# A change to a kernel

A Trainium2 kernel in Tile for eight cores. Each change is traced through the code before it is run; then its result is given, and at the end why.

## The inputs

From the reference program:

~~~python
D_MODEL = 2048
BATCH = 1
SEQ = 256
DEPTH = 1
HEAD_DIM = 64
N_MIX_HEADS = D_MODEL // HEAD_DIM
A_HEADS = 3 * N_MIX_HEADS // 8
B_GROUPS = N_MIX_HEADS // 4
C_HEADS = N_MIX_HEADS - A_HEADS - B_GROUPS
A_WIDTH = A_HEADS * HEAD_DIM
B_WIDTH = B_GROUPS * HEAD_DIM
C_WIDTH = C_HEADS * HEAD_DIM
D_MIX = A_WIDTH + B_WIDTH + C_WIDTH
DILATED_PATTERNS = ((128, 1), (512, 4), (2048, 16))
BLOCK = 128
REL_BUCKETS = 32
REL_MAX_DISTANCE = 2048
CHUNK = 128
W_LORA = 64
A_LORA = 64
G_LORA = 256
C_LORA = W_LORA + A_LORA + G_LORA
C_IN_COLS = 3 * C_WIDTH + C_LORA
RWKV_GN_EPS = 64e-5
MEM_TOKENS = 256
MEM_HEADS = 4
MEM_HEAD_DIM = 128
MEM_INNER = MEM_HEADS * MEM_HEAD_DIM
D_FF = 5632
CONV_WIDTH = 3
IN_COLS = 3 * A_WIDTH + 2 * B_WIDTH + C_IN_COLS
NORM_EPS = 1e-6
NEG_INF = -1e30
kernel_name = 'hybrid_dilated_sgu_rwkv7_block'
~~~

The reference program's inputs, by name, type and shape, before any split over the cores:

~~~text
x: bfloat16 [1, 256, 2048]
mem: bfloat16 [1, 256, 2048]
rel_bias_table: bfloat16 [32, 12]
sandwich_gains: bfloat16 [1, 6, 2048]
mem_src_gain: bfloat16 [1, 2048]
w_in: bfloat16 [1, 2048, 6016]
w_out: bfloat16 [1, 2048, 2048]
attn_out_gain: bfloat16 [1, 768]
sgu_norm_gain: bfloat16 [1, 512]
sgu_w: bfloat16 [1, 8, 128, 128]
sgu_b: bfloat16 [1, 8, 128]
sgu_out_gain: bfloat16 [1, 512]
rwkv_mu: bfloat16 [1, 2688]
rwkv_w0: bfloat16 [1, 768]
rwkv_w_up: bfloat16 [1, 64, 768]
rwkv_a0: bfloat16 [1, 768]
rwkv_a_up: bfloat16 [1, 64, 768]
rwkv_g_up: bfloat16 [1, 256, 768]
rwkv_k_k: bfloat16 [1, 768]
rwkv_k_a: bfloat16 [1, 768]
rwkv_r_k: bfloat16 [1, 12, 64]
rwkv_ln_gain: bfloat16 [1, 768]
rwkv_ln_bias: bfloat16 [1, 768]
mem_wq: bfloat16 [1, 2048, 512]
mem_wkv: bfloat16 [1, 2048, 1024]
mem_wo: bfloat16 [1, 512, 2048]
ffn_w_up: bfloat16 [1, 2048, 11264]
ffn_conv_w: bfloat16 [1, 3, 11264]
ffn_conv_b: bfloat16 [1, 11264]
ffn_w_down: bfloat16 [1, 5632, 2048]
~~~

## The kernel

This version passes the check below. Parts that the changes do not touch are left out, as marked.

~~~python
import numpy as np
import ml_dtypes
import concourse.bass as bass
import concourse.tile as tile
from concourse import mybir
BF = mybir.dt.bfloat16
F32 = mybir.dt.float32
OP = mybir.AluOpType
AF = mybir.ActivationFunctionType
AX = mybir.AxisListType
ALL = ("core_a", "core_b", "hbm")
AW, BW, CW = 768, 512, 768
ZB = 3 * AW
ZC = ZB + 2 * BW
ZL = ZC + 3 * CW
FF = 5632
def input_shard_spec():
    return {
        "sgu_w": (None, ALL, None, None),
        "sgu_b": (None, ALL, None),
        "sgu_norm_gain": (None, ALL),
        "sgu_out_gain": (None, ALL),
        "w_out": (None, None, ALL),
        "mem_wq": (None, ALL, None),
        "mem_wo": (None, None, ALL),
        "ffn_w_down": (None, None, ALL),
    }
def _bucket(d):
    me = 16
    d = np.maximum(d, 0)
    scaled = np.log(np.maximum(d, 1) / me) / np.log(2048 / me)
    large = np.minimum(me + (scaled * (32 - me)).astype(np.int32), 31)
    return np.where(d < me, d, large).astype(np.int32)
def _consts():
    bf = ml_dtypes.bfloat16
    p = np.arange(128)[:, None]
    f = np.arange(128)[None, :]
    ident = (p == f).astype(np.float32)
    flip = (p + f == 127).astype(np.float32)
    j = np.arange(256)[None, :]
    d = 128 + p - j
    n = ((d >= 0) & (d <= 128)).astype(int) + ((d >= 0) & (d % 4 == 0)) + ((d >= 0) & (d % 16 == 0))
    L = np.where(n > 0, np.log(np.maximum(n, 1)), -1e30).astype(np.float32)
    Lhi = L.astype(bf).astype(np.float32)
    Llo = np.where(n > 0, L - Lhi, 0.0)
    oh = np.zeros((128, 384), np.float32)
    m = np.arange(384)
    dd = 255 - m
    b = _bucket(dd)
    for i in range(384):
        if dd[i] >= 0:
            oh[b[i], i] = 1.0
    blk = ((p // 64) == (f // 64)).astype(np.float32)
    cen = ident - blk / 64.0
    sL = (f < p).astype(np.float32)
    sU = (p < f).astype(np.float32)
    iU = (p <= f).astype(np.float32)
    return np.concatenate([flip, Lhi, Llo, oh, blk, cen, sL, sU, iU], axis=1).astype(bf), ident.astype(bf)
def _coefs():
    co = np.zeros((8, 5, 128), np.float32)
    for c in range(8):
        for i in range(48):
            ch = 48 * c + i
            if ch < 64:
                co[c, 0:4, i] = (-1.0, 2.0, 2.0, 0.0)
            elif ch < 128:
                co[c, 0:4, i] = (0.0, 0.0, 0.0, 1.0)
            else:
                co[c, 0:4, i] = (0.0, 1.0, 1.0, 0.0)
        co[c, 4] = 1.0
        if c % 2 == 0:
            co[c, 4, 64:] = 0.5
        else:
            co[c, 4, :64] = 0.5
    return co.astype(ml_dtypes.bfloat16)
def kernel(tc, ins, outs):
    nc = tc.nc
    G = [list(range(8))]
    cbig, cid = _consts()
    h_cb = nc.inline_tensor(cbig, name="k_cbig")
    h_id = nc.inline_tensor(cid, name="k_ident")
    h_co = nc.inline_tensor(_coefs(), name="k_coef")
    PE, V, S, P = nc.tensor, nc.vector, nc.scalar, nc.gpsimd
    out = outs[0]
    NLN = "natural_log_exp_and_others"
    import contextlib
    ET = mybir.EngineType
    ORDER = "cppcccccccmcmmmmmmmmmcmmbcmmbmmbambcbmbmammcmabbcbmcbmcmctctbctbcamcccbtmcbbcatabacccmccccbcsmacbbbbcccacabmacacacmccccccscccamcaamaaacaaaaccccccammcsacmscmcmcccaacaascacccmcaaccscacamaabcamcccmcmsacacamacccabsbacmcmccmacmbamsccsccaaaasacmccbmaacbwmcccbccbmcwwsmccwmcscbcwwcccwcacmcmccsccmbcwcccccccccccmmwcmccccycwywyyy"
    with (
        tc.sbuf_pool(name="sb", bufs=1) as sb,
        tc.psum_pool(name="ps", bufs=2) as pp,
        tc.psum_pool(name="p1", bufs=1) as pq,
        tc.tile_pool(name="dr", bufs=1, space=bass.MemoryType.DRAM) as dr,
    ):
        cur = [sb]
        def T(shape, dt, name):
            return cur[0].tile(shape, dt, name=name, tag=name)
        def Q(shape, dt, name):
            return sb.tile(shape, dt, name=name, tag=name)
        def PS(tag, dt=F32):
            return (pq if tag in "OM" else pp).tile([128, 512 if dt == F32 else 1024], dt, name="ps" + tag, tag="ps" + tag)
        mm = PE.matmul
        S.preload_act_table_set(NLN)
        d_x = [T([128, 8, 256], BF, f"d_x{j}") for j in range(2)]
        d_act = [T([128, 8, 256], BF, f"d_act{i}") for i in range(6)]
        d_bs = T([128, 8, 4], F32, "d_bs")
        d_ab = T([8, 512], BF, "d_ab")
        d_s1 = T([8, 256], BF, "d_s1")
        d_s2 = T([128, 8, 4], F32, "d_s2")
        d_s3 = T([8, 256], BF, "d_s3")
        d_s4 = T([8, 256], BF, "d_s4")
        d_s5 = [T([128, 8, 1], F32, f"d_s5{t}") for t in range(2)]
        shared = [*d_x, *d_act, d_bs, d_ab, d_s1, d_s2, d_s3, d_s4, *d_s5]
        def halves(t, lo):
            return t[:, 4 * lo:4 * lo + 4, :].rearrange("p r (a f) -> p (r a) f", a=2)
        d_lo = d_act[0][0:48]
        d_A = d_act[1][:]
        d_B = d_act[2][64:128]
        d_C = [halves(d_act[3], c) for c in range(2)]
        d_q1, d_q2 = halves(d_act[4], 0), halves(d_act[4], 1)
        d_o = halves(d_act[5], 0)
        d_out = [d_act[t][:] for t in range(2)]
        NX = 26
        cc_cm = tc.collective(replica_groups=G, shared_outs=[t[:] for t in shared], sems=NX)
        cc = cc_cm.__enter__()
        free_sems = list(cc.sems)
        def xch(dst_ap, src_ap, pattern, a2a=False):
            kw = {"rearrange": pattern} if a2a else {"repeat": pattern}
            s = free_sems.pop(0)
            inc = cc.remote_dma_broadcast_einops(dst_ap, src_ap, remote_sem=s, **kw)
            cc.wait_inc(s, inc, acquire=[dst_ap])
        AG = "R p f -> S p R f"
        A2A = "R p S f -> S p R f"
        ROWS = "R p f -> S (R p) f"
        pid = nc.partition_id()
        hoff = (pid + pid // 2) * 64
        hd = pid // 2
        ident = Q([128, 128], BF, "ident")
        pT1 = Q([128, 32], F32, "pT1")
        pT2 = Q([128, 80], F32, "pT2")
        xT = Q([128, 2, 256], F32, "xT")
        KT = Q([128, 256], BF, "KT")
        Vm = Q([128, 2, 128], BF, "Vm")
        woA, woAo, woC, woCo = (Q([128, 4, 256], BF, n) for n in ("woA", "woAo", "woC", "woCo"))
        woB = Q([128, 8, 256], BF, "woB")
        wqa = Q([128, 2, 512], BF, "wqa")
        wqb = Q([128, 2, 512], BF, "wqb")
        wo = Q([128, 4, 256], BF, "wo")
        g5 = Q([128, 256], BF, "g5")
        ones = Q([128, 128], BF, "ones")
        eps6 = Q([128, 1], F32, "eps6")
        lnh = Q([128, 1], F32, "lnh")
        pSa = Q([128, 256], F32, "pSa")
        st2 = Q([128, 8, 4], F32, "st2")
        scol = Q([128, 2, 4], BF, "scol")
        g34 = Q([128, 2, 1], F32, "g34")
        rab = Q([128, 512], F32, "rab")
        ep_cm = tc.sbuf_pool(name="early", bufs=1)
        cur[0] = ep_cm.__enter__()
        x_nat = T([128, 2, 2048], BF, "nat")
        wl = T([128, 16, 48], BF, "wl")
        lw = T([48, 10, 128], BF, "lw")
        wk, wr, wv = (T([128, 16, 128], BF, n) for n in ("wk", "wr", "wv"))
        wB = T([128, 16, 2, 64], BF, "wB")
        waq, wak, wav = (T([128, 16, 128], BF, n) for n in ("waq", "wak", "wav"))
        prm0 = T([32, 128], BF, "prm0")
        prm1 = T([16, 128], BF, "prm1")
        prm2 = T([80, 128], BF, "prm2")
        P.memset(lw[:], 0.0)
        V.memset(prm1[:], 0.0)
        V.memset(prm2[:], 0.0)
        V.memset(ones[:], 1.0)
        zer = T([128, 128], BF, "zer")
        V.memset(zer[:], 0.0)
        onesf = T([128, 256], F32, "onesf")
        V.memset(onesf[:], 1.0)
        V.memset(eps6[:], 1e-6)
        V.memset(lnh[:], float(-0.5 * np.log(128.0)))
        epsg = T([128, 1], F32, "epsg")
        V.memset(epsg[:], 64e-5)
        b12 = T([128, 1], F32, "b12")
        V.memset(b12[:], float(12 * np.log(2.0)))
        V.memset(scol[:], 0.0)
        S.dma_start(out=ident[:], in_=h_id[:, :])
        S.dma_start(out=prm0[0:16], in_=ins["sandwich_gains"][0, 0, :].rearrange("(k p) -> k p", p=128))
        xr = ins["x"][0].rearrange("(t p) d -> p t d", p=128)
        for q in range(4):
            for t in range(2):
                nc.sync.dma_start(out=x_nat[:, t, q * 512:(q + 1) * 512], in_=xr[:, t, q * 512:(q + 1) * 512])
        w_in_k = ins["w_in"][0].rearrange("(k p) c -> p k c", p=128)
        nc.sync.dma_start(out=wl[:], in_=w_in_k[:, :, bass.ds(pid * 48 + ZL, 48)])
        def row(tile_, r, ap, n=1, w=128, c0=0, eng=None):
            (eng or P).dma_start(out=tile_[r:r + n, c0:c0 + w], in_=ap)
        def vec(nm, o, w=128):
            return ins[nm][0, bass.ds(o, w)].rearrange("(o p) -> o p", o=1)
        row(prm0, 16, ins["mem_src_gain"][0, :].rearrange("(k p) -> k p", p=128), n=16)
        row(prm1, 10, vec("rwkv_mu", pid * 48 + 3 * CW, 48), w=48)
        row(prm1, 11, h_co[bass.ds(pid, 1), :, :].rearrange("o p f -> (o p) f"), n=5)
        row(prm1, 0, vec("rwkv_w0", hoff))
        row(prm1, 1, vec("rwkv_a0", hoff))
        row(prm1, 2, vec("rwkv_k_k", hoff))
        row(prm1, 3, vec("rwkv_k_a", hoff))
        row(prm1, 4, ins["rwkv_mu"][0, 0:3 * CW].rearrange("(s q) -> s q", s=3)[:, bass.ds(hoff, 128)], n=3)
        row(prm1, 7, vec("rwkv_ln_gain", hoff))
        row(prm1, 8, vec("rwkv_ln_bias", hoff))
        row(prm1, 9, ins["rwkv_r_k"][0].rearrange("h d -> (h d)")[bass.ds(hoff, 128)].rearrange("(o p) -> o p", o=1))
        for j in range(2):
            row(prm2, 16 + 5 * j, ins["sandwich_gains"][0, 0:5, bass.ds(pid * 256 + 128 * j, 128)], n=5)
        row(prm2, 26, vec("attn_out_gain", hoff))
        row(prm2, 27, ins["sgu_norm_gain"][0, :].rearrange("(o p) -> o p", o=1), w=64, c0=64)
        row(prm2, 28, ins["sgu_out_gain"][0, :].rearrange("(o p) -> o p", o=1), w=64, c0=64)
        for u in range(2):
            off = pid * 704 + u * FF
            for jj in range(3):
                row(prm2, 29 + 15 * u + 5 * jj, ins["ffn_conv_w"][0, jj, bass.ds(off, 640)].rearrange("(t p) -> t p", p=128), n=5)
            row(prm2, 59, ins["ffn_conv_w"][0, :, bass.ds(off + 640, 64)], n=3, w=64, c0=64 * u)
            row(prm2, 62 + 5 * u, vec("ffn_conv_b", off, 640).rearrange("o (t p) -> (o t) p", p=128), n=5)
            row(prm2, 72, vec("ffn_conv_b", off + 640, 64), w=64, c0=64 * u)
        def load_cols(dst, src_k, col, width, nk=4):
            for k in range(0, 16, nk):
                nc.sync.dma_start(out=dst[:, k:k + nk, :], in_=src_k[:, k:k + nk, bass.ds(col, width)])
        sp = nc.sync
        def act(*a, **k):
            return S.activation(*a, **k)
        def rstd(dst, src, n, eps):
            act(dst, src, AF.Ln, bias=eps, scale=1.0 / n)
            return act(dst, dst, AF.Exp, scale=-0.5)
        def sigm(t):
            act(t, t, AF.Exp, scale=-1.0)
            act(t, t, AF.Ln, bias=1.0)
            act(t, t, AF.Exp, scale=-1.0)
        g0f = T([128, 16], F32, "g0f")
        gmf = T([128, 16], F32, "gmf")
        pt = PS("A", BF)
        PE.transpose(pt[:, 0:16], prm0[0:16], ident[0:16, 0:16])
        V.tensor_copy(g0f[:], pt[:, 0:16])
        identf = Q([128, 128], F32, "identf")
        V.tensor_copy(identf[:], ident[:])
        def load_T(nat, gf, hT, q, tag, on_act):
            pt = PS(tag, BF)
            pv = pt[:].rearrange("p (k t c) -> p k t c", k=4, t=2)
            for t in range(2):
                for k in range(4):
                    kk = 4 * q + k
                    PE.transpose(pv[:, k, t, :], nat[:, t, kk * 128:(kk + 1) * 128], ident[:])
            if on_act:
                for k in range(4):
                    kk = 4 * q + k
                    act(hT[:, kk, :], pt[:, k * 256:(k + 1) * 256], AF.Copy, scale=gf[:, kk:kk + 1])
            else:
                V.tensor_tensor(hT[:, 4 * q:4 * q + 4, :], pt[:].rearrange("p (k c) -> p k c", k=4),
                                gf[:, 4 * q:4 * q + 4].unsqueeze(2).broadcast_to([128, 4, 256]), OP.mult)
        jv = T([128, 512], BF, "jv")
        js_ = T([128, 512], BF, "js")
        def sq_act(nat, t, q, st):
            act(js_[:], nat[:, t, q * 512:(q + 1) * 512], AF.Square, accum_out=st[:, t, q:q + 1])
        def sq_dve(nat, t, q, st):
            V.scalar_tensor_tensor(jv[:], nat[:, t, q * 512:(q + 1) * 512], 1.0, nat[:, t, q * 512:(q + 1) * 512],
                                   OP.mult, OP.mult, accum_out=st[:, t, q:q + 1])
        def row_rs(st, nm):
            rs = T([128, 2], F32, nm + "_rs")
            V.tensor_reduce(rs[:], st[:], AX.X, OP.add)
            rstd(rs[:], rs[:], 2048, eps6[:, 0:1])
            return rs
        def row_R(rs, nm, ptag):
            dg = T([128, 2, 128], F32, nm + "_dg")
            pr = PS(ptag)
            for t in range(2):
                V.tensor_scalar(dg[:, t, :], identf[:], rs[:, t:t + 1], None, OP.mult)
            for t in range(2):
                mm(pr[:, t * 128:(t + 1) * 128], onesf[:, 0:128], dg[:, t, :], start=True, stop=True)
            R0 = T([128, 256], F32, nm + "_R")
            S.copy(R0[:], pr[:, 0:256])
            return R0
        ms = tc.manual_schedule(engines={ET.SP, ET.PE, ET.DVE, ET.Activation, ET.Pool})
        ms.__enter__()
        hT = T([128, 16, 256], BF, "h_T")
        st0 = T([128, 2, 4], F32, "h_st")
        for q in range(4):
            load_T(x_nat, g0f, hT, q, "CACA"[q], q % 2 == 1)
            if q == 0:
                sq_act(x_nat, 0, 0, st0)
                sq_act(x_nat, 0, 1, st0)
            if q == 1:
                sq_dve(x_nat, 1, 0, st0)
                sq_dve(x_nat, 1, 1, st0)
        sq_act(x_nat, 0, 2, st0)
        sq_dve(x_nat, 1, 2, st0)
        sq_act(x_nat, 0, 3, st0)
        sq_dve(x_nat, 1, 3, st0)
        rs0 = row_rs(st0, "h")
        load_cols(wk, w_in_k, hoff + ZC + CW, 128)
        cb = T([128, 1664], BF, "cb")
        tabl = T([32, 2], BF, "tabl")
        sp.dma_start(out=tabl[:], in_=ins["rel_bias_table"][:, bass.ds(pid + pid // 2, 2)])
        sp.dma_start(out=cb[0:32, 640:1024], in_=h_cb[0:32, 640:1024])
        nc.sync.dma_start(out=cb[:, 1024:1664], in_=h_cb[:, 1024:1664])
        flip, Lhi, Llo, oh = cb[:, 0:128], cb[:, 128:384], cb[:, 384:640], cb[0:32, 640:1024]
        blk, cen, mLU, mI = cb[:, 1024:1152], cb[:, 1152:1280], cb[:, 1280:1536], cb[:, 1536:1664]
        load_cols(wr, w_in_k, hoff + ZC, 128)
        cs = bass.ds(hoff, 128)
        wup, aup, gup = ins["rwkv_w_up"][0], ins["rwkv_a_up"][0], ins["rwkv_g_up"][0]
        nc.sync.dma_start(out=lw[0:48, 0, :], in_=wup[0:48, cs])
        nc.sync.dma_start(out=lw[0:16, 1, :], in_=wup[48:64, cs])
        nc.sync.dma_start(out=lw[16:48, 2, :], in_=aup[0:32, cs])
        nc.sync.dma_start(out=lw[0:32, 3, :], in_=aup[32:64, cs])
        nc.sync.dma_start(out=lw[32:48, 4, :], in_=gup[0:16, cs])
        nc.sync.dma_start(out=lw[0:48, 5:10, :], in_=gup[16:256, cs].rearrange("(s p) c -> p s c", p=48))
        load_cols(wv, w_in_k, hoff + ZC + 2 * CW, 128)
        m_nat = T([128, 2, 2048], BF, "nat")
        mr = ins["mem"][0].rearrange("(t p) d -> p t d", p=128)
        for q in range(4):
            for t in range(2):
                sp.dma_start(out=m_nat[:, t, q * 512:(q + 1) * 512], in_=mr[:, t, q * 512:(q + 1) * 512])
        big, small = [], []
        def lrow(*a, **k):
            small.append(lambda: row(*a, **k))
        def lcols(dst, src_k, col, width, nk=4):
            for k in range(0, 16, nk):
                big.append(lambda k=k: sp.dma_start(out=dst[:, k:k + nk, :], in_=src_k[:, k:k + nk, bass.ds(col, width)]))
        for u in range(2):
            for k in range(0, 16, 8):
                (nc.sync.dma_start(out=wB[:, k:k + 8, u, :], in_=w_in_k[:, k:k + 8, bass.ds(pid * 64 + ZB + (1 - u) * BW, 64)]))
        load_cols(waq, w_in_k, hoff, 128)
        load_cols(wak, w_in_k, hoff + AW, 128)
        load_cols(wav, w_in_k, hoff + 2 * AW, 128)
        sp.dma_start(out=cb[:, 0:640], in_=h_cb[:, 0:640])
        wkv = ins["mem_wkv"][0].rearrange("(k p) c -> p k c", p=128)
        wmk = T([128, 16, 128], BF, "wmk")
        wmv = T([128, 16, 128], BF, "wmv")
        lcols(wmk, wkv, hd * 128, 128)
        lcols(wmv, wkv, hd * 128 + 512, 128)
        sgb = T([128, 128], BF, "sgb")
        small.insert(0, lambda: sp.dma_start(out=sgb[64:128], in_=ins["sgu_b"][0, 0, :].unsqueeze(0).broadcast_to([64, 128])))
        sgw = T([128, 128], BF, "sgw")
        small.insert(0, lambda: sp.dma_start(out=sgw[:], in_=ins["sgu_w"][0, 0]))
        while big or small:
            if big:
                big.pop(0)()
            if small:
                small.pop(0)()
        def proj(w, tag, M=128):
            ps = PS(tag)
            for k in range(16):
                mm(ps[0:M, 0:256], w(k), hT[:, k, :], start=(k == 0), stop=(k == 15))
            return ps
        pzl = proj(lambda k: wl[:, k, :], "C", 48)
        R0 = row_R(rs0, "h", "X")
        pt = PS("O", BF)
        PE.transpose(pt[:, 0:16], prm1[:], ident[0:16, 0:16])
        V.tensor_copy(pT1[:, 0:16], pt[:, 0:16])
        W0, A0, KK, KA, MUR, MUK, MUV, LNG, LNB, RK, MUL, CAL, CBE, CGA, CDE, WDT = range(16)
        def c1(i):
            return pT1[:, i:i + 1]
# ... lines 355 to 357 left out
        def HS(h):
            return slice(64 * h, 64 * h + 64)
        def c3(ap):
            return ap.rearrange("p (c t) -> p c t", c=2)
        def pg(i, j):
            return pT2[:, 16 + 5 * j + i:17 + 5 * j + i]
        def cvi(i, jj):
            if i == 10:
                return pT2[:, 59 + jj:60 + jj]
            u, t = divmod(i, 5)
            return pT2[:, 29 + 15 * u + 5 * jj + t:30 + 15 * u + 5 * jj + t]
        def cvb(i):
            return pT2[:, 72:73] if i == 10 else pT2[:, 62 + i:63 + i]
        def qpart(w, src, dst, nm, tags):
            qs = T([128, 8, 128], BF, nm)
            for h in range(4):
                pq = PS(tags[h])
                for j in range(2):
                    mm(pq[:, 0:256], w[:, j, 128 * h:128 * h + 128], src[:, j, :], start=(j == 0), stop=(j == 1))
                o_ = qs[:, 2 * h:2 * h + 2, :].rearrange("p a b -> p (a b)")
                if h % 2 == 0:
                    S.copy(o_, pq[:, 0:256])
                else:
                    V.tensor_copy(o_, pq[:, 0:256])
            xch(dst, qs[:], A2A, a2a=True)
        RbT, NR = [], []
        AR = BK = bkn = bon = glng = kp = ob = pO = zr = zv = None
        def lerp(ps, M, one_m, mu, nm):
            u = T([128, 256], F32, nm + '_u')
            V.tensor_tensor(u[0:M], ps[0:M, 0:256], R0[0:M], OP.mult)
            yield
            z = T([128, 256], F32, nm)
            act(z[0:M], u[0:M], AF.Copy, scale=pT1[0:M, one_m:one_m + 1])
            yield
            V.scalar_tensor_tensor(z[0:M, 1:256], u[0:M, 0:255], pT1[0:M, mu:mu + 1], z[0:M, 1:256], OP.mult, OP.add)
            yield
            return z
# ... lines 395 to 410 left out
        def c_stream():
# ... lines 412 to 454 left out
            for i in range(2):
                mm(pu[:, 0:256], lw[:, i, :], d_lo[:, i, :], start=i == 0, stop=i == 1)
            yield
            sw = T([128, 256], F32, 'sw')
# ... lines 459 to 463 left out
            for i in range(2):
                mm(pa[:, 0:256], lw[:, 2 + i, :], d_lo[:, 1 + i, :], start=i == 0, stop=i == 1)
            yield
            sa = T([128, 256], F32, 'sa')
# ... lines 468 to 503 left out
            AR = T([128, 2, 2, 128], BF, 'AR')
            BK = T([128, 2, 2, 128], BF, 'BK')
# ... lines 506 to 519 left out
            MM, NK = ([], [])
            for h in range(2):
# ... lines 522 to 527 left out
                M = T([128, 2, 2, 128], BF, f'MM{h}')
# ... lines 529 to 533 left out
            for h in range(2):
# ... lines 535 to 539 left out
                N = T([128, 2, 128], BF, f'NK{h}')
# ... lines 541 to 555 left out
            for lv in range(7):
                nMM = []
                if lv < 6:
                    for h in range(2):
                        M = MM[h]
# ... lines 561 to 585 left out
                MM = nMM
# ... lines 587 to 597 left out
            pAT = PS('C', BF)
            PE.transpose(pAT[:, 0:128], Apn[:], ident[:])
            yield
            ApT = T([128, 128], BF, 'ApT')
# ... lines 602 to 609 left out
            def ypart(c, U):
                pY = PS('C')
                for h in range(2):
                    mm(pY[HS(h), 0:128], vn[:, c, HS(h)], NR[h][:, c, :], start=True, stop=False, skip_group_check=True)
                yield
                if c == 1:
                    mm(pY[:, 0:128], Sbd[:], AR[:, 1, 1, :], start=False, stop=False, skip_group_check=True)
                    yield
                for h in range(2):
                    mm(pY[HS(h), 0:128], U[:, h, :], RbT[h][:, c, :], start=False, stop=True, skip_group_check=True)
                yield
                return pY
# ... lines 622 to 651 left out
        def side():
# ... lines 653 to 672 left out
            for i in range(2):
                PE.transpose(pbk[:, i * 128:(i + 1) * 128], BK[:, 0, i, :], ident[:])
            yield
            bkn = T([128, 2, 128], BF, 'bkn')
# ... lines 677 to 679 left out
            for i in range(6):
                mm(pg_[:, 0:256], lw[:, 4 + i, :], d_lo[:, 2 + i, :], start=i == 0, stop=i == 5)
            yield
            gT = T([128, 256], F32, 'gT')
# ... lines 684 to 698 left out
        def tfn():
# ... lines 700 to 706 left out
            bd = dr.tile([2, 384], BF, name='bd')
# ... lines 708 to 714 left out
        def two(ap):
            return ap.rearrange("p (j t) -> p j t", j=2)
        def bc2(ap):
            return ap.unsqueeze(1).broadcast_to([128, 2, 256])
# ... lines 719 to 742 left out
        def afn():
# ... lines 744 to 756 left out
            for t in range(2):
                for k in range(16):
                    mm(ps[:, t * 128:(t + 1) * 128], hT[:, k, t * 128:(t + 1) * 128], wav[:, k, :], start=k == 0, stop=k == 15)
            yield
            for t in range(2):
# ... lines 762 to 785 left out
            def soft(pr, den, t):
                nk = 128 * (t + 1)
                V.reciprocal(den[:], den[:])
                yield
                V.tensor_scalar(pr[:, 0:nk], pr[:, 0:nk], den[:, 0:1], None, OP.mult)
                yield
            def pvo(pr, h, t):
                nk = 128 * (t + 1)
                pt = PS('A', BF)
                for b in range(t + 1):
                    PE.transpose(pt[:, b * 128:(b + 1) * 128], pr[:, b * 128:(b + 1) * 128], ident[:])
                yield
                prT = T([128, 256], BF, f'prT{h}{t}')
                S.copy(prT[:, 0:nk], pt[:, 0:nk])
                yield
                return prT
            def pvm(prT, h, t):
                for b in range(t + 1):
                    mm(pO[HS(h), t * 128:(t + 1) * 128], va[:, b, HS(h)], prT[:, b * 128:(b + 1) * 128], start=b == 0, stop=b == t)
                yield
# ... lines 806 to 819 left out
        def bfn():
# ... lines 821 to 849 left out
            for t in range(2):
                PE.transpose(gnat[:, t, :], gel[0:64, t * 128:(t + 1) * 128], ident[0:64, 0:64])
            yield
            gn = T([128, 2, 64], F32, 'gn')
# ... lines 854 to 865 left out
            pw = PS('A', BF)
            PE.transpose(pw[:, 0:128], sgm[:], ident[:])
            yield
            sgT = T([128, 128], BF, 'sgT')
# ... lines 870 to 932 left out
        def memf():
            pt = PS('M', BF)
            PE.transpose(pt[:, 0:32], prm0[:], ident[0:32, 0:32])
            yield
            S.copy(gmf[:], pt[:, 16:32])
# ... lines 938 to 940 left out
            for q in range(4):
                pt = PS('M', BF)
                pv = pt[:].rearrange('p (k t c) -> p k t c', k=4, t=2)
                for t in range(2):
                    for k in range(4):
                        PE.transpose(pv[:, k, t, :], m_nat[:, t, (4 * q + k) * 128:(4 * q + k + 1) * 128], ident[:])
                yield
                V.tensor_tensor(mT[:, 4 * q:4 * q + 2, :], pt[:, 0:512].rearrange('p (k c) -> p k c', k=2), gmf[:, 4 * q:4 * q + 2].unsqueeze(2).broadcast_to([128, 2, 256]), OP.mult)
# ... lines 949 to 976 left out
            for j in range(2):
                for t in range(2):
                    PE.transpose(pt[:, j * 256 + t * 128:j * 256 + (t + 1) * 128], xc_nat[:, t, j * 128:(j + 1) * 128], ident[:])
            yield
            xTb = T([128, 2, 256], BF, 'xTb')
            S.copy(xTb[:].rearrange('p a b -> p (a b)'), pt[:, 0:512])
            yield
            P.tensor_copy(xT[:].rearrange('p a b -> p (a b)'), xTb[:].rearrange('p a b -> p (a b)'))
            yield
            for j in range(2):
                act(wqa[:, j, :], wq[:, j, :], AF.Copy, scale=pg(2, j))
                yield
                V.tensor_scalar(wqb[:, j, :], wqa[:, j, :], pg(1, j), None, OP.mult)
                yield
            sqx = T([128, 2, 256], BF, 'sqx')
            act(sqx[:].rearrange('p a b -> p (a b)'), xTb[:].rearrange('p a b -> p (a b)'), AF.Square)
            yield
            for j in range(2):
                V.tensor_tensor(scol[:, j, 1:2], pg(1, j), pg(1, j), OP.mult)
                yield
                V.tensor_scalar(scol[:, j, 2:3], pg(1, j), 2.0, None, OP.mult)
                yield
                V.tensor_copy(scol[:, j, 0:1], ones[:, 0:1])
                yield
                V.tensor_tensor(g34[:, j, :], pg(3, j), pg(4, j), OP.mult)
                yield
            p1 = PS('M')
            for t in range(2):
                for j in range(2):
                    mm(p1[:, t:t + 1], sqx[:, j, t * 128:(t + 1) * 128], ones[:, 0:1], start=j == 0, stop=j == 1)
            yield
            for t in range(2):
                V.tensor_copy(st2[:, t:8:2, 3], p1[:, t:t + 1].broadcast_to([128, 4]))
                yield
            yield from qpart_g(wqa, xTb, d_q1, 'qs1', 'MMMM')
        def pfn():
            pt = PS('M', BF)
            PE.transpose(pt[:, 0:80], prm2[:], ident[0:80, 0:80])
            yield
            S.copy(pT2[:], pt[:, 0:80])
            yield
        xc_nat = T([128, 2, 256], BF, "xc_nat")
        sp.dma_start(out=xc_nat[:], in_=xr[:, :, bass.ds(pid * 256, 256)])
        wq = T([128, 2, 512], BF, "wq")
        sp.dma_start(out=wq[:], in_=ins["mem_wq"][0].rearrange("(k p) c -> p k c", p=128))
        wout = ins["w_out"][0]
        for (e, o, base) in ((woA, woAo, 0), (woC, woCo, AW + BW)):
            v = wout[base:base + 768, :].rearrange("(g p) c -> p g c", p=192)
            sp.dma_start(out=e[:], in_=v[0:128])
            sp.dma_start(out=o[64:128], in_=v[128:192])
        sp.dma_start(out=woB[64:128], in_=wout[AW:AW + BW, :].rearrange("(g p) c -> p g c", p=64))
        sp.dma_start(out=wo[:], in_=ins["mem_wo"][0].rearrange("(k p) c -> p k c", p=128))
        sp.dma_start(out=g5[:], in_=ins["sandwich_gains"][0, 5, bass.ds(pid * 256, 256)].unsqueeze(0).broadcast_to([128, 256]))
        streams = {"c": c_stream(), "s": side(), "a": afn(), "b": bfn(), "w": wfn(), "m": memf(), "p": pfn(), "t": tfn(), "y": yfn()}
        for ch in ORDER:
            next(streams[ch], None)
        ep_cm.__exit__(None, None, None)
        lp_cm = tc.sbuf_pool(name="late", bufs=1, reuse_waits="tile")
        cur[0] = lp_cm.__enter__()
        wu = [T([128, 4, 1408], BF, f"wu{k}") for k in range(4)]
        fu = ins["ffn_w_up"][0].rearrange("(k p) c -> p k c", p=128)
        o0, o1 = pid * 704, pid * 704 + FF
        def wuld(k, n, c, o, w):
            sp.dma_start(out=wu[k // 4][:, k % 4:k % 4 + n, c:c + w], in_=fu[:, k:k + n, bass.ds(o, w)])
        for k in range(0, 16, 2):
            wuld(k, 2, 0, o0, 256)
            wuld(k, 2, 768, o1, 256)
        for k in range(16):
            wuld(k, 1, 256, o0 + 256, 448)
            wuld(k, 1, 1024, o1 + 256, 384)
            if k % 4 == 3:
                wuld(k - 3, 4, 704, o1 + 640, 64)
        wd = [T([128, 8, 256], BF, f"wd{i}") for i in range(6)]
        fd = ins["ffn_w_down"][0].rearrange("(r q) c -> q r c", q=704)
        for i in range(6):
            for r in range(0, 8, 2):
                if i < 5:
                    sp.dma_start(out=wd[i][:, r:r + 2, :], in_=fd[i * 128:(i + 1) * 128, r:r + 2, :])
            if i == 5:
                for r in range(0, 8, 4):
                    sp.dma_start(out=wd[i][64:128, r:r + 4, :], in_=fd[640:704, r:r + 4, :])
        ms.__exit__(None, None, None)
        pyC = PS("C")
        for c in range(2):
            cs_ = slice(128 * c, 128 * c + 128)
            for j in range(2):
                js = slice(128 * j, 128 * j + 128)
                o_ = pyC[:, 256 * j + 128 * c:256 * j + 128 * c + 128]
                for r in range(0, 8, 2):
                    mm(o_, woC[:, r // 2, js], d_C[c][:, r, :], start=(r == 0), stop=False, skip_group_check=True)
                for r in range(1, 8, 2):
                    mm(o_, woCo[64:128, r // 2, js], d_C[c][64:128, r, :], start=False, stop=(r == 7), skip_group_check=True)
        yb = T([128, 2, 256], BF, "yb")
        sqy = T([128, 2, 256], BF, "sqyy")
        xy = T([128, 2, 256], BF, "xy")
        for j in range(2):
            V.tensor_tensor(yb[:, j, :], y[:, j, :], two(pyC[:])[:, j, :], OP.add)
            act(sqy[:, j, :], yb[:, j, :], AF.Square)
        qpart(wqb, yb, d_q2, "qs2", "CACA")
        for j in range(2):
            V.tensor_tensor(xy[:, j, :], yb[:, j, :], xT[:, j, :], OP.mult)
        p1 = PS("X")
        for t in range(2):
            for j in range(2):
                mm(p1[:, 4 * t:4 * t + 2], sqy[:, j, t * 128:(t + 1) * 128], scol[:, j, 0:2], start=(j == 0), stop=(j == 1))
            for j in range(2):
                mm(p1[:, 4 * t + 2:4 * t + 3], xy[:, j, t * 128:(t + 1) * 128], scol[:, j, 2:3], start=(j == 0), stop=(j == 1))
        for t in range(2):
            V.tensor_copy(st2[:, t:8:2, 0:3], p1[:, 4 * t:4 * t + 3].unsqueeze(1).broadcast_to([128, 4, 3]))
        xch(d_s2[:], st2[:], A2A, a2a=True)
        V.tensor_tensor(y[:], y[:], two(pyC[:]), OP.add)
        ps = PS("A")
        for r in range(8):
            mm(ps[:, 0:256], d_q1[:, r, :], KT[:], start=(r == 0), stop=(r == 7))
        S.copy(pSa[:], ps[:, 0:256])
        def rows_out(sq, dst, nm, tag):
            p1 = PS(tag)
            for j in range(2):
                mm(p1[0:1, 0:256], ones[:, 0:1], sq[:, j, :], start=(j == 0), stop=(j == 1))
            rw = T([1, 256], BF, nm + "_row")
            V.tensor_copy(rw[:], p1[0:1, 0:256])
            xch(dst[:], rw[:], ROWS)
        def rows_in(dst, nm, tag):
            p2 = PS(tag)
            mm(p2[:, 0:256], ones[0:8, :], dst[:], start=True, stop=True)
            R = T([128, 256], F32, nm + "_R")
            rstd(R[:], p2[:, 0:256], 2048, eps6[:, 0:1])
            return R
        rows_out(sqy, d_s1, "r1", "X")
        ss = T([128, 4], F32, "ss")
        V.tensor_reduce(ss[:], d_s2[:].rearrange("p r f -> p f r"), AX.X, OP.add)
        r1 = T([128, 1], F32, "r1c")
        rstd(r1[:], ss[:, 0:1], 2048, eps6[:, 0:1])
        r2 = T([128, 2], F32, "r2c")
        act(r2[:, 0:1], ss[:, 1:2], AF.Identity, scale=r1[:, 0:1], bias=ss[:, 2:3])
        act(r2[:, 1:2], r2[:, 0:1], AF.Relu, scale=r1[:, 0:1], bias=ss[:, 3:4])
        sc = T([128, 1], F32, "sc")
        act(sc[:], r2[:, 1:2], AF.Ln, bias=eps6[:, 0:1], scale=1.0 / 2048)
        act(sc[:], sc[:], AF.Exp, scale=-0.5, bias=lnh[:, 0:1])
        pS2 = PS("A")
        for r in range(8):
            mm(pS2[:, 0:256], d_q2[:, r, :], KT[:], start=(r == 0), stop=(r == 7))
        sS = T([128, 256], F32, "sS")
        V.scalar_tensor_tensor(sS[:], pS2[:, 0:256], r1[:, 0:1], pSa[:], OP.mult, OP.add)
        nmx = T([128, 1], F32, "nmx")
        V.tensor_reduce(nmx[:], sS[:], AX.X, OP.max, negate=True)
        V.tensor_tensor(nmx[:], nmx[:], sc[:], OP.mult)
        Pm = T([128, 256], BF, "Pm")
        dn = T([128, 1], F32, "dn")
        act(Pm[:], sS[:], AF.Exp, bias=nmx[:, 0:1], scale=sc[:, 0:1], accum_out=dn[:, 0:1])
        V.reciprocal(dn[:], dn[:])
        V.tensor_scalar(Pm[:], Pm[:], dn[:, 0:1], None, OP.mult)
        pt = PS("A", BF)
        for b in range(2):
            PE.transpose(pt[:, b * 128:(b + 1) * 128], Pm[:, b * 128:(b + 1) * 128], ident[:])
        PmT = T([128, 256], BF, "PmT")
        V.tensor_copy(PmT[:], pt[:, 0:256])
        po = PS("A")
        for b in range(2):
            mm(po[:, 0:128], Vm[:, b, :], PmT[:, b * 128:(b + 1) * 128], start=(b == 0), stop=(b == 1))
        oT = T([128, 128], BF, "oT")
        V.tensor_copy(oT[:], po[:, 0:128])
        xch(d_o, oT[:], AG)
        R1 = rows_in(d_s1, "r1", "X")
        x1 = T([128, 2, 256], F32, "x1")
        x1g = T([128, 2, 256], F32, "x1g")
        for j in range(2):
            V.scalar_tensor_tensor(x1[:, j, :], y[:, j, :], pg(1, j), R1[:], OP.mult, OP.mult)
            V.tensor_tensor(x1[:, j, :], x1[:, j, :], xT[:, j, :], OP.add)
            act(x1g[:, j, :], x1[:, j, :], AF.Copy, scale=pg(4, j))
        py2 = [PS("C"), PS("C")]
        for j in range(2):
            for h in range(4):
                mm(py2[j][:, 0:256], wo[:, h, 128 * j:128 * j + 128], d_act[5][:, h, :], start=(h == 0), stop=(h == 3))
        sq3 = T([128, 2, 256], BF, "sq3")
        for j in range(2):
            act(sq3[:, j, :], py2[j][:, 0:256], AF.Square)
        rows_out(sq3, d_s3, "r3", "X")
        yg = T([128, 2, 256], F32, "ygg")
        y3 = T([128, 2, 256], F32, "y3")
        for j in range(2):
            act(yg[:, j, :], py2[j][:, 0:256], AF.Copy, scale=g34[:, j, :])
            V.tensor_scalar(y3[:, j, :], py2[j][:, 0:256], pg(3, j), None, OP.mult)
        R3 = rows_in(d_s3, "r3", "X")
        x2g = T([128, 2, 256], BF, "x2g")
        x2 = T([128, 2, 256], F32, "x2")
        for j in range(2):
            V.tensor_tensor(yg[:, j, :], yg[:, j, :], R3[:], OP.mult)
            V.tensor_tensor(x2g[:, j, :], yg[:, j, :], x1g[:, j, :], OP.add)
            xch(d_x[j][:], x2g[:, j, :], AG)
        sq4 = T([128, 2, 256], BF, "sq4")
        for j in range(2):
            V.tensor_tensor(y3[:, j, :], y3[:, j, :], R3[:], OP.mult)
            V.tensor_tensor(x2[:, j, :], y3[:, j, :], x1[:, j, :], OP.add)
            act(sq4[:, j, :], x2[:, j, :], AF.Square)
        rows_out(sq4, d_s4, "r4", "X")
        upt = [T([128, 258], BF, f"upt{i}") for i in range(11)]
        for u in upt:
            P.memset(u[:, 0:2], 0.0)
        def upmm(i, ps, j):
            c0_ = i * 128 if i < 5 else (768 + (i - 5) * 128 if i < 10 else 640)
            for r in range(8):
                k = 2 * r + j
                mm(ps[:, 0:256], wu[k // 4][:, k % 4, c0_:c0_ + 128], d_x[j][:, r, :], start=(j == 0 and r == 0), stop=(j == 1 and r == 7))
        def conv(i, ps):
            u = upt[i]
            V.tensor_tensor(u[:, 2:258], ps[:, 0:256], R4[:], OP.mult)
            cv = T([128, 256], F32, f"cv{i}")
            act(cv[:], u[:, 2:258], AF.Identity, bias=cvb(i), scale=cvi(i, 2))
            V.scalar_tensor_tensor(cv[:], u[:, 1:257], cvi(i, 1), cv[:], OP.mult, OP.add)
            V.scalar_tensor_tensor(cv[:], u[:, 0:256], cvi(i, 0), cv[:], OP.mult, OP.add)
            return cv
        x2n = T([128, 2, 256], F32, "x2n")
        def natural_x2():
            pt = PS("X")
            for j in range(2):
                for t in range(2):
                    PE.transpose(pt[:, t * 256 + j * 128:t * 256 + (j + 1) * 128], x2[:, j, t * 128:(t + 1) * 128], identf[:])
            S.copy(x2n[:].rearrange("p a b -> p (a b)"), pt[:, 0:512])
        pd = [PS("O"), PS("M")]
        order = [0, 1, 2, 3, 4, 5]
        def down(i, ts=(0, 1)):
            sl_ = slice(0, 128) if i < 5 else slice(64, 128)
            for t in ts:
                for r in range(8):
                    mm(pd[t][:, 0:256], d_act[i][sl_, r, t * 128:(t + 1) * 128], wd[i][sl_, r, :],
                       start=(i == order[0] and r == 0), stop=(i == order[-1] and r == 7), skip_group_check=True)
        pend = {}
        ms = tc.manual_schedule(engines={ET.PE})
        ms.__enter__()
        for i, tg in ((0, "C"), (5, "A"), (1, "C"), (6, "A")):
            pend[i] = PS(tg)
        for i in (0, 5):
            upmm(i, pend[i], 0)
        R4 = rows_in(d_s4, "r4", "X")
        for i in (0, 5):
            upmm(i, pend[i], 1)
        for i in (1, 6):
            upmm(i, pend[i], 0)
            upmm(i, pend[i], 1)
        tags = iter("XCAXCAXCAXCA")
        def up(i):
            if i in pend:
                return conv(i, pend[i])
            ps = PS(next(tags))
            upmm(i, ps, 0)
            upmm(i, ps, 1)
            return conv(i, ps)
        last = None
        for n, i in enumerate(order):
            av = T([128, 256], BF, f"av{i}")
            ge = T([128, 256], F32, f"ge{i}")
            if i < 5:
                gt = up(i)
                vl = up(5 + i)
                last = act(ge[:], gt[:], AF.Gelu_apprx_tanh)
                V.tensor_tensor(av[:], ge[:], vl[:], OP.mult)
                xch(d_act[i][:], av[:], AG)
            else:
                cv = up(10)
                last = act(ge[64:128, :], cv[0:64, :], AF.Gelu_apprx_tanh)
                V.tensor_tensor(av[64:128, :], ge[64:128, :], cv[64:128, :], OP.mult)
                xch(d_act[i][64:128, :, :], av[64:128, :], AG)
            if n == 1:
                natural_x2()
            if n >= 2:
                down(order[n - 2])
        with tc.issue_after(last.ins if hasattr(last, "ins") else last):
            pre = S.preload_act_table_set(NLN)
        outv = out[0].rearrange("(t p) (r c) -> p t r c", p=128, r=8)
        down(order[4])
        def out_stat(t):
            down(order[5], (t,))
            st5 = T([128, 1], F32, f"st5{t}")
            jk5 = T([128, 256], BF, f"jk5{t}")
            act(jk5[:], pd[t][:, 0:256], AF.Square, accum_out=st5[:])
            xch(d_s5[t][:], st5[:], AG)
        def out_fin(t):
            r5 = T([128, 1], F32, f"r5{t}")
            V.tensor_reduce(r5[:], d_s5[t][:].rearrange("p r f -> p f r"), AX.X, OP.add)
            rstd(r5[:], r5[:], 2048, eps6[:, 0:1])
            tf = T([128, 256], F32, f"tf{t}")
            V.scalar_tensor_tensor(tf[:], pd[t][:, 0:256], r5[:, 0:1], g5[:], OP.mult, OP.mult)
            ot = T([128, 256], BF, f"ot{t}")
            V.tensor_tensor(ot[:], tf[:], x2n[:, t, :], OP.add)
            xch(d_out[t], ot[:], AG)
            (nc.sync if t == 0 else nc.scalar).dma_start(out=outv[:, t], in_=d_out[t])
        out_stat(0)
        out_stat(1)
        out_fin(0)
        out_fin(1)
        ms.__exit__(None, None, None)
        lp_cm.__exit__(None, None, None)
        cc_cm.__exit__(None, None, None)
~~~

## The check

Each version is built for the chip and then run in the instruction-level simulator with its race detector on. The run must end, and the outputs must be finite and agree with the reference within bounds. A version can fail by a data race, a semaphore race, a deadlock, NaN or inf, wrong values, a read of memory that it has not written, or a refusal by the build. The simulator fills memory that was never written with NaN and refuses most reads of bytes that still belong to an earlier tile. Tile gives a tile its slot at its first write; tiles of one tag take their slots in the order in which the code first writes them, while other ready work may be reordered; a deadlock over slots is found when the kernel is built.

## Change 1, to the kernel above

~~~diff
--- before.py
+++ after.py
@@ -158,11 +158,12 @@
         ep_cm = tc.sbuf_pool(name="early", bufs=1)
         cur[0] = ep_cm.__enter__()
         x_nat = T([128, 2, 2048], BF, "nat")
+        hT = T([128, 16, 256], BF, "h_T")
         wl = T([128, 16, 48], BF, "wl")
-        lw = T([48, 10, 128], BF, "lw")
         wk, wr, wv = (T([128, 16, 128], BF, n) for n in ("wk", "wr", "wv"))
         wB = T([128, 16, 2, 64], BF, "wB")
         waq, wak, wav = (T([128, 16, 128], BF, n) for n in ("waq", "wak", "wav"))
+        lw = T([48, 10, 128], BF, "lw")
         prm0 = T([32, 128], BF, "prm0")
         prm1 = T([16, 128], BF, "prm1")
         prm2 = T([80, 128], BF, "prm2")
@@ -274,7 +275,6 @@
             return R0
         ms = tc.manual_schedule(engines={ET.SP, ET.PE, ET.DVE, ET.Activation, ET.Pool})
         ms.__enter__()
-        hT = T([128, 16, 256], BF, "h_T")
         st0 = T([128, 2, 4], F32, "h_st")
         for q in range(4):
             load_T(x_nat, g0f, hT, q, "CACA"[q], q % 2 == 1)
@@ -1046,16 +1046,9 @@
             wuld(k, 1, 1024, o1 + 256, 384)
             if k % 4 == 3:
                 wuld(k - 3, 4, 704, o1 + 640, 64)
-        wd = [T([128, 8, 256], BF, f"wd{i}") for i in range(6)]
-        fd = ins["ffn_w_down"][0].rearrange("(r q) c -> q r c", q=704)
-        for i in range(6):
-            for r in range(0, 8, 2):
-                if i < 5:
-                    sp.dma_start(out=wd[i][:, r:r + 2, :], in_=fd[i * 128:(i + 1) * 128, r:r + 2, :])
-            if i == 5:
-                for r in range(0, 8, 4):
-                    sp.dma_start(out=wd[i][64:128, r:r + 4, :], in_=fd[640:704, r:r + 4, :])
         ms.__exit__(None, None, None)
+        ms = tc.manual_schedule(engines={ET.PE, ET.SP})
+        ms.__enter__()
         pyC = PS("C")
         for c in range(2):
             cs_ = slice(128 * c, 128 * c + 128)
@@ -1084,6 +1077,17 @@
         for t in range(2):
             V.tensor_copy(st2[:, t:8:2, 0:3], p1[:, 4 * t:4 * t + 3].unsqueeze(1).broadcast_to([128, 4, 3]))
         xch(d_s2[:], st2[:], A2A, a2a=True)
+        gate = T([128, 8], BF, "gate")
+        sp.dma_start(out=gate[:], in_=d_q2[:, 0, 0:8])
+        wd = [T([128, 8, 256], BF, f"wd{i}") for i in range(6)]
+        fd = ins["ffn_w_down"][0].rearrange("(r q) c -> q r c", q=704)
+        for i in range(6):
+            for r in range(0, 8, 2):
+                if i < 5:
+                    sp.dma_start(out=wd[i][:, r:r + 2, :], in_=fd[i * 128:(i + 1) * 128, r:r + 2, :])
+            if i == 5:
+                for r in range(0, 8, 4):
+                    sp.dma_start(out=wd[i][64:128, r:r + 4, :], in_=fd[640:704, r:r + 4, :])
         V.tensor_tensor(y[:], y[:], two(pyC[:]), OP.add)
         ps = PS("A")
         for r in range(8):
@@ -1202,8 +1206,6 @@
                     mm(pd[t][:, 0:256], d_act[i][sl_, r, t * 128:(t + 1) * 128], wd[i][sl_, r, :],
                        start=(i == order[0] and r == 0), stop=(i == order[-1] and r == 7), skip_group_check=True)
         pend = {}
-        ms = tc.manual_schedule(engines={ET.PE})
-        ms.__enter__()
         for i, tg in ((0, "C"), (5, "A"), (1, "C"), (6, "A")):
             pend[i] = PS(tg)
         for i in (0, 5):
~~~

### Trace

1. The hunks in order.
   - Hunk 1: the `hT` declaration moves up, and `lw` moves below `waq, wak, wav`. Both stay in pool `early`, with the same tags and shapes.
   - Hunk 2: the old `hT` line goes.
   - Hunk 3: the `wd` tiles and their 22 SP loads leave the first manual schedule, and a schedule over PE and SP opens before `pyC`.
   - Hunk 4: after `xch(d_s2...)` comes `gate`, [128, 8] bf16, loaded by SP from `d_q2[:, 0, 0:8]`, then the `wd` loads.
   - Hunk 5: the later PE-only schedule opening goes.

2. Are names defined before use? `P.memset(lw[:], 0.0)` stands after the `prm2` declaration, so after `lw`. `hT` is first written in `load_T`, below its new line. No tag is doubled and sizes are unchanged. Hunks 1 and 2 close.

3. Is the manual schedule balanced? The first `ms` exits, the second enters, and the last `ms.__exit__` closes it. One exit per enter; closed.

4. Are the loads complete? i=0..4 give r=0,2,4,6, which is 20 DMAs of 128 partitions. i=5 gives r=0,4 on partitions 64:128. `down(5)` reads only `slice(64, 128)`. `wd` is first read by `down(order[0])` at n=2, after the loads. Nothing unwritten is read.

5. Does fixed PE order deadlock? The printed order is `pyC`, four `qpart` pairs on C, A, C, A, `p1` on X, `ps` on A, the r1 row on X, `pS2`, the transposes, `po`, then the rest. `pyC` holds one C slot while h=0 and h=2 need C. The copy of h=0 frees the other slot. Even if h=2 had to take `pyC`'s slot, its last reader `V.tensor_tensor(y[:], y[:], two(pyC[:]), OP.add)` needs no later PE result, and DVE is not manual here. For `pend`, the tags C, A, C, A fit two slots each, and both `py2` tiles were read earlier. No cycle shows.

6. Does fixed SP order deadlock across cores? `gate` needs every core's q2 send. Those sends come from `qpart`, written before `gate`, and need no core's `wd`. The `wd` loads may wait for early tiles, whose accesses all stand earlier in the code. No cycle shows, though where `y` lives is in left-out lines.

7. Is the new DMA legal? Source and destination are SBUF, bf16 on both sides, partitions in dim 0, 16 bytes per row. SP may issue it. Growth is one tiny tile; the space sum is skipped.

8. Is the read of `d_q2` ordered after its arrival? `cc.wait_inc(s, inc, acquire=[dst_ap])` names those bytes, so the load follows the full increment.

9. Is the read finished before the bytes are overwritten? `d_q2` is half 1 of `d_act[4]`. At n=4, `xch(d_act[i][:], av[:], AG)` makes every core write every other core's `d_act[4]`. Locally the send has a WAR on the gate load. A peer B's write into core A needs a chain from A's gate completion to B's send. For the old reader, `pS2` on PE, that chain exists: `pS2`, `sS`, `Pm`, `oT`, then `xch(d_o, oT[:], AG)`, which B receives before its x2 and up projections.

10. Does `gate` have such a chain? No instruction reads `gate`. The `wd` loads follow it in issue order, and the Trainium skill's DMA page says two DMAs through one queue are not ordered; only a completion semaphore is. If a `wd` load happened to wait for it, the printed consumer would be PE at `down`. `down(0)` stands after A's sends for acts 0 to 2, and `down(1)` after act 3. B's act 4 send needs of A, through B's `down(1)`, only A's act 1, sent before A's `down(0)`. So this path does not bring A's gate completion to B.

11. Could something else bring it? If the exchanges were issued from SP, and SP waited for `gate` on semaphore reuse within the `wd` loads, the `d_s1` and `d_o` sends would carry it. The issuing engine and any ready signal of `remote_dma_broadcast_einops` are not printed. In time, the 16-byte load finishes far ahead, so values would stay right; the exposure is to the race detector.

12. Order and space checks close. The one unclosed access is the DMA read of `d_q2` against peers' later writes of `d_act[4]`: no printed line orders them across cores. A data race is the forecast, tempered by the hidden exchange mechanism, which may order it.

Verdict before the run: it fails with a data race (chance of passing: 46 in 100).

### Result

The version failed with a data race.

~~~text
concourse.bass_interp.WorkerRaceCondition: Worker process crashed during simulation: 1 (exit code 1), 2 (exit code 1), 3 (exit code 1), 4 (exit code 1), 6 (exit code 1), 8 (exit code 1)
Worker 1 raised bass_rust.RaceCondition: Multi-core race on d_act4_112: prior op issued by core 0, current op issued by core 4 (detected on core 0)
WRITE(d_act4_112) without proper synchronization with prior op READ(d_act4_112) that updates DMAHW3_88 to 272, but this WRITE only waited on DMAHW3_88 >= 256. The prior op is SDMA packets on HWDGE queue of SP (qSPDynamicHW) engines 0,1,2,3,4,5,6,7,8,9,10,11,12,13,14,15 (#126 on engine 0).
Prior Instruction I-1415 :  SP DMACopy wait:S[DVE_88]>=59 out=[dt.bfloat16@gate_1414_set:[[8, 128], [1, 8]]] in=[dt.bfloat16@d_act4_112_set+1024:[[2048, 128], [1, 8]]] queue=qSPDynamicHW mode=Copy oob_is_err=True cce_op=AluOpType.bypass single_packet=False ant_dge_precooked=False  update:S[DMAHW3_88]+=16 layer=timed_kernel
Current Instruction I-1888 :  PL RemoteDMABroadcastHostgenTriggerAnt wait:S[DVE_88]>=204 out=[dt.bfloat16@d_act4_112_set:[[2048, 128], [1, 2048]]] in=[dt.bfloat16@av4_1840_set:[[256, 128], [1, 256]]] contiguous_bytes=512 remote_sem=121 remote_sem_name=collective_20_88 local_sem_update=SyncUpdate(sync_type='semaphore', id=148, ant_name='DMAHOSTGEN1_88', update_mode='sem-add-imm', update_value=16, update_reg=None) src_stride_d=0 src_stride_i=262144 src_stride_j=0 dst_stride_s=512 dst_stride_i=262144 dst_stride_j=0 dim_i=128 dim_j=1 dst_shared=False cce=0 cce_dtype=0 replica_group_size=8 port_pee [cut]
Prior Instruction Traceback:
File "kernel.py", line 1081, in kernel
sp.dma_start(out=gate[:], in_=d_q2[:, 0, 0:8])
Current Instruction Traceback:
File "kernel.py", line 1236, in kernel
xch(d_act[i][:], av[:], AG)
~~~

## Trying a fix

Steps 9 and 10 found it: I-1415, the unread `gate` load, raises DMAHW3_88 to 272, while core 4's act 4 broadcast I-1888 (printed cut) carries only 256. A's `d_o` send must follow the load; writing `gate` into `oT` supplies that and keeps the q2 gate.

~~~diff
--- before.py
+++ after.py
@@ -1140,4 +1140,5 @@
             mm(po[:, 0:128], Vm[:, b, :], PmT[:, b * 128:(b + 1) * 128], start=(b == 0), stop=(b == 1))
         oT = T([128, 128], BF, "oT")
+        V.tensor_copy(oT[:, 0:8], gate[:])
         V.tensor_copy(oT[:], po[:, 0:128])
         xch(d_o, oT[:], AG)
~~~

The small copy waits for `gate`, the full copy overwrites its columns, and the `d_o` send follows both. Every peer needs all eight `d_o` slices for `py2`, hence before act 4, so 272 reaches I-1888. Values and space stay the same. DVE now waits on q2 arrival, but q2 needs only earlier `qpart` work, so no cycle appears. The remaining risk is a second fault that the first race hid, such as an ordering the fixed SP queue exposes. Chance of passing: 87 in 100.

The patched version passed the check.

The run confirms that a pass follows once `gate` feeds `oT`; it was not run on a chip. This cures the fault at the price of one more wait: the `oT` copy also waits for the load. "A's `d_o` send must follow the load" is too strict: another send that every peer needs before act 4, such as that of `d_s3`, could carry the completion as well (not run). "DVE now waits on q2 arrival" is false as news: `sS` already reads `pS2`, so only the wait for `gate` is new. Untested: `d_s2`, received once in the printed lines, could be the source, with `gate` in F32 and its shape fitted.

## Why change 1 failed

The message states the rule: a peer's write must be ordered after this core's earlier read. `cc.wait_inc` orders only the receiver's own later accesses, so a peer learns of the read's end through a send that waits for it. Before the change only the `pS2` matmuls read `d_q2`, and the `d_o` send followed them. The load stands several exchanges before act 4 in the code, though no wait guarantees that a chip would read in time (not run). In change 1 no line reads `gate`, so a late read could spoil only `gate` and not the outputs.

The trace in hindsight. The forecast was right, by the true cause; steps 9 and 10 decided it.

Step 11 is wrong in one number, "the 16-byte load": the load moves 16 bytes in each of 128 partitions, 2,048 in all, as step 7's "16 bytes per row" implies. The argument does not turn on it. Its reason for right values, that the load finishes far ahead, is not guaranteed either; they stay right because nothing reads `gate`.

Step 10 is too broad where it says that two DMAs through one queue are not ordered. Within one ring a later packet's write comes after an earlier packet's read, and the access at stake here is a read. Its conclusion stands, because the path through `down` brings no `wd` completion of A to B before B's act 4 send.

The result settles step 11's doubt: the exchange is issued on PL, not SP.

To carry over. When a read is added of a buffer which peers later overwrite by a remote DMA, look for a chain of waits from the end of that read to each peer's write, such as a send from this core that follows the read and that the peers wait for before they write; a local acquire of the arrival does not order the peers' next write.
